# Weight-stationary matmuls widened to stream both halves of the split activations at once, with the PSUM pools regrouped to fit

A Trainium2 kernel in Tile, reviewed for correctness before it was run.

## The reference

~~~python
import math
import jax, jax.numpy as jnp
from jax import lax
import numpy as np
D_MODEL = 1024
BATCH = 1
SEQ = 256
DEPTH = 2
D_FF = 2816
D_POOL = 256
POOL_WINDOWS = (2, 4, 8, 16)
POOL_GROUP = D_POOL // len(POOL_WINDOWS)
D_CONV = 256
CONV_WIDTH = 3
NA_HEADS = 8
NA_HEAD_DIM = 64
D_NA = NA_HEADS * NA_HEAD_DIM
D_MIX = D_POOL + D_CONV + D_NA
GRID_W = 64
NA_ROWS = 8
NA_COLS = 16
D_IN = D_POOL + 3 * D_CONV + 3 * D_NA
ALPHA = (2.0 * DEPTH) ** 0.25
BETA = (8.0 * DEPTH) ** -0.25
LN_EPS = 1e-5
NEG_INF = -1e30
kernel_name = "hybrid_pool_conv_natten_encoder"
def layer_norm(x, g, b):
    xf = x.astype(jnp.float32)
    mu = jnp.mean(xf, axis=-1, keepdims=True)
    var = jnp.mean(jnp.square(xf - mu), axis=-1, keepdims=True)
    y = (xf - mu) * lax.rsqrt(var + LN_EPS)
    return (y * g.astype(jnp.float32) + b.astype(jnp.float32)).astype(x.dtype)
def swiglu(x, w_gate, w_up, w_down):
    return (jax.nn.silu(x @ w_gate) * (x @ w_up)) @ w_down
def pool_mixer(u, pool_w, pool_scale):
    bsz, s, _ = u.shape
    ng = len(POOL_WINDOWS)
    uf = u.astype(jnp.float32).reshape(bsz, s, ng, POOL_GROUP)
    cs = jnp.concatenate([jnp.zeros((bsz, 1, ng, POOL_GROUP), jnp.float32),
                          jnp.cumsum(uf, axis=1)], axis=1)
    t = jnp.arange(s)
    outs = []
    for g, w in enumerate(POOL_WINDOWS):
        lo = jnp.clip(t - w // 2, 0, s)
        hi = jnp.clip(t - w // 2 + w, 0, s)
        cnt = (hi - lo).astype(jnp.float32)[None, :, None]
        mean = (cs[:, hi, g] - cs[:, lo, g]) / cnt
        outs.append(mean - uf[:, :, g])
    p = jnp.stack(outs, axis=2).astype(u.dtype)
    y = jnp.einsum('bsgc,gcd->bsgd', p, pool_w) * pool_scale.reshape(ng, POOL_GROUP)
    return y.reshape(bsz, s, D_POOL)
def gated_conv_mixer(gate_b, gate_c, h, conv_w):
    z = gate_c * h
    zp = jnp.pad(z, ((0, 0), (1, 1), (0, 0)))
    y = conv_w[0] * zp[:, :-2] + conv_w[1] * zp[:, 1:-1] + conv_w[2] * zp[:, 2:]
    return gate_b * y
def neighbourhood_attention(q, k, v, rpb):
    bsz, s, _ = q.shape
    rows = s // GRID_W
    kr = min(NA_ROWS, rows)
    shp = (bsz, rows, GRID_W, NA_HEADS, NA_HEAD_DIM)
    q, k, v = q.reshape(shp), k.reshape(shp), v.reshape(shp)
    r = jnp.arange(rows)
    row_start = jnp.clip(r - kr // 2, 0, rows - kr)
    row_idx = row_start[:, None] + jnp.arange(kr)[None, :]
    kb = k[:, row_idx]
    vb = v[:, row_idx]
    c = jnp.arange(GRID_W)
    col_start = jnp.clip(c - NA_COLS // 2, 0, GRID_W - NA_COLS)
    col_valid = (c[None, :] >= col_start[:, None]) & (c[None, :] < col_start[:, None] + NA_COLS)
    dr = row_idx - r[:, None] + (NA_ROWS - 1)
    dc = jnp.clip(c[None, :] - c[:, None], -(NA_COLS - 1), NA_COLS - 1) + (NA_COLS - 1)
    bias = rpb[:, dr[:, None, :, None], dc[None, :, None, :]]
    scores = jnp.einsum('brqhd,brikhd->bhrqik', q, kb).astype(jnp.float32) * (NA_HEAD_DIM ** -0.5)
    scores = scores + bias.astype(jnp.float32)
    scores = jnp.where(col_valid[:, None, :], scores, NEG_INF)
    p = jax.nn.softmax(scores, axis=(-2, -1)).astype(v.dtype)
    o = jnp.einsum('bhrqik,brikhd->brqhd', p, vb)
    return o.reshape(bsz, s, D_NA)
def setup_inputs(seed: int = 0) -> dict:
    key = jax.random.key(seed)
    ks = jax.random.split(key, 16)
    L, D, F = DEPTH, D_MODEL, D_FF
    nrm = lambda k, shp: jax.random.normal(k, shp, jnp.float32)
    x = nrm(ks[0], (BATCH, SEQ, D))
    ffn1_w_gate = nrm(ks[1], (L, D, F)) * D ** -0.5
    ffn1_w_up = nrm(ks[2], (L, D, F)) * D ** -0.5
    ffn1_w_down = nrm(ks[3], (L, F, D)) * (BETA * F ** -0.5)
    ffn2_w_gate = nrm(ks[4], (L, D, F)) * D ** -0.5
    ffn2_w_up = nrm(ks[5], (L, D, F)) * D ** -0.5
    ffn2_w_down = nrm(ks[6], (L, F, D)) * (BETA * F ** -0.5)
    col_scale = jnp.concatenate([
        jnp.ones((D_POOL + 2 * D_CONV,), jnp.float32),
        jnp.full((D_CONV,), BETA, jnp.float32),
        jnp.ones((2 * D_NA,), jnp.float32),
        jnp.full((D_NA,), BETA, jnp.float32)])
    w_in = nrm(ks[7], (L, D, D_IN)) * D ** -0.5 * col_scale
    pool_w = nrm(ks[8], (L, len(POOL_WINDOWS), POOL_GROUP, POOL_GROUP)) * POOL_GROUP ** -0.5
    pool_scale = 1.0 + 0.1 * nrm(ks[9], (L, D_POOL))
    conv_w = nrm(ks[10], (L, CONV_WIDTH, D_CONV)) * CONV_WIDTH ** -0.5
    rpb = 0.02 * nrm(ks[11], (L, NA_HEADS, 2 * NA_ROWS - 1, 2 * NA_COLS - 1))
    w_out = nrm(ks[12], (L, D_MIX, D)) * (BETA * D_MIX ** -0.5)
    ln_g = 1.0 + 0.05 * nrm(ks[13], (L, 3, D))
    ln_b = 0.02 * nrm(ks[14], (L, 3, D))
    return {"x": x,
            "ffn1_w_gate": ffn1_w_gate, "ffn1_w_up": ffn1_w_up, "ffn1_w_down": ffn1_w_down,
            "ffn2_w_gate": ffn2_w_gate, "ffn2_w_up": ffn2_w_up, "ffn2_w_down": ffn2_w_down,
            "w_in": w_in, "pool_w": pool_w, "pool_scale": pool_scale, "conv_w": conv_w,
            "rpb": rpb, "w_out": w_out, "ln_g": ln_g, "ln_b": ln_b}
def reference(x, ffn1_w_gate, ffn1_w_up, ffn1_w_down, ffn2_w_gate, ffn2_w_up, ffn2_w_down,
              w_in, pool_w, pool_scale, conv_w, rpb, w_out, ln_g, ln_b):
    splits = np.cumsum([D_POOL, D_CONV, D_CONV, D_CONV, D_NA, D_NA])
    for l in range(DEPTH):
        x = layer_norm(ALPHA * x + 0.5 * swiglu(x, ffn1_w_gate[l], ffn1_w_up[l], ffn1_w_down[l]),
                       ln_g[l, 0], ln_b[l, 0])
        proj = x @ w_in[l]
        u, gb, gc, h, q, k, v = jnp.split(proj, splits, axis=-1)
        y_a = pool_mixer(u, pool_w[l], pool_scale[l])
        y_b = gated_conv_mixer(gb, gc, h, conv_w[l])
        y_c = neighbourhood_attention(q, k, v, rpb[l])
        y = jnp.concatenate([y_a, y_b, y_c], axis=-1) @ w_out[l]
        x = layer_norm(ALPHA * x + y, ln_g[l, 1], ln_b[l, 1])
        x = layer_norm(ALPHA * x + 0.5 * swiglu(x, ffn2_w_gate[l], ffn2_w_up[l], ffn2_w_down[l]),
                       ln_g[l, 2], ln_b[l, 2])
    return x
_drawn_inputs = setup_inputs
def setup_inputs(seed=0):
    import zlib
    import numpy as np
    out = dict(_drawn_inputs(seed))
    spreads = {}
    factors = {'pool_scale': 2.667, 'rpb': 64.0}
    for name, (base, spread) in spreads.items():
        noise = np.random.default_rng([zlib.crc32(name.encode()), seed]).standard_normal(out[name].shape)
        drawn = base * np.exp(spread * noise) if base else spread * noise
        out[name] = __import__('jax').numpy.asarray(drawn.astype(out[name].dtype))
    for name, factor in factors.items():
        out[name] = (out[name] * factor).astype(out[name].dtype)
    return out
~~~

## The kernel before

This version passed the check below.

~~~python
import math
from contextlib import ExitStack
import concourse.bass as bass
import concourse.tile as tile
from concourse import mybir
from concourse.masks import make_identity
from concourse._compat import with_exitstack
F32 = mybir.dt.float32
F32R = mybir.dt.float32r
AF = mybir.ActivationFunctionType
ALU = mybir.AluOpType
AX = mybir.AxisListType
PSUM = bass.MemoryType.PSUM
P = 128
SEQ = 256
NT = SEQ // P
D = 1024
KC = D // P
DFF = 2816
DEPTH = 2
HEADS = 8
HD = 64
GRID = 64
ROWS = SEQ // GRID
NA_COLS = 16
WINDOWS = (2, 4, 8, 16)
PADL = 8
ALPHA = (2.0 * DEPTH) ** 0.25
EPS = 1e-5
NEG = -1e30
QB = GRID // 2
KW = QB + NA_COLS // 2
KOFF = GRID - KW
WIN = KW + NA_COLS // 2
TABW = WIN + QB - 1
TAB0 = QB - NA_COLS // 2
W_SLOTS = 24
RAW_SLOTS = 4
PZ = 4
ORDER = (0, 1, 4, 5, 6, 7, 2, 3)
_BACC = {"dynamic_dma_scratch_size": 1024}
X1_AT = 4
X1_TR = 3
LN_TR = (4.5, 7.2)
GB_AT = 14.0
H_TR = 4.1
U_TR = 2.6
POOL_AT = 16.0
A_S = 1.5
A_STEP = 0.8
A_NORM = 2.6
A_TR = 1.2
A_PV = 1.4
MM512 = 0.218
MM256 = 0.1095
class Pacer:
    def __init__(self, units, load):
        self.clock = 0.0
        self.hooks = []
        self.count = 0
        self.plan = units
        self.load = load
        self.next = 0
        self.live = {}
        self.limit = W_SLOTS // 2
        self.stop = len(units)
    def at(self, delay, tag, fn):
        self.hooks.append((self.clock + delay, self.count, tag, fn))
        self.count += 1
    def run(self, due):
        while True:
            found = sorted((h for h in self.hooks if due(h)), key=lambda h: (h[0], h[1]))
            if not found:
                return
            self.hooks.remove(found[0])
            found[0][3]()
    def step(self, us):
        self.clock += us
        self.run(lambda h: h[0] <= self.clock)
        self.pump(1)
    def need(self, tag):
        self.run(lambda h: h[2] == tag)
    def emit(self):
        key, src, shape = self.plan[self.next]
        self.next += 1
        self.live[key] = self.load(src, shape)
    def pump(self, most):
        while most and self.next < self.stop and len(self.live) < self.limit:
            self.emit()
            most -= 1
    def get(self, key):
        while key not in self.live:
            assert len(self.live) < self.limit, (key, list(self.live))
            self.emit()
        return self.live[key]
    def free(self, key):
        del self.live[key]
@with_exitstack
def encoder_kernel(
    ctx: ExitStack,
    tc: tile.TileContext,
    x, f1g, f1u, f1d, f2g, f2u, f2d,
    w_in, pool_w, pool_scale, conv_w, rpb, w_out, ln_g, ln_b,
    out,
):
    nc = tc.nc
    PE, ACT, DVE, POOL, SP = nc.tensor, nc.scalar, nc.vector, nc.gpsimd, nc.sync
    cp = ctx.enter_context(tc.tile_pool(name="cp", bufs=1))
    rawp = ctx.enter_context(tc.tile_pool(name="rawp", bufs=RAW_SLOTS))
    wp = ctx.enter_context(tc.tile_pool(name="wp", bufs=W_SLOTS))
    hp = ctx.enter_context(tc.tile_pool(name="hp", bufs=6))
    xp = ctx.enter_context(tc.tile_pool(name="xp", bufs=1))
    tp = ctx.enter_context(tc.tile_pool(name="tp", bufs=5))
    ap_ = ctx.enter_context(tc.tile_pool(name="ap", bufs=6))
    bp = ctx.enter_context(tc.tile_pool(name="bp", bufs=1))
    sp = ctx.enter_context(tc.tile_pool(name="sp", bufs=4))
    ps_acc = ctx.enter_context(tc.tile_pool(name="ps_acc", bufs=4, space=PSUM))
    ps_mm = ctx.enter_context(tc.tile_pool(name="ps_mm", bufs=4, space=PSUM))
    ctx.enter_context(tc.manual_schedule(engines={PE.engine, ACT.engine, DVE.engine, POOL.engine, SP.engine}))
    counter = [0]
    def nm(s):
        counter[0] += 1
        return f"{s}_{counter[0]}"
    def f32(t):
        return t.bitcast(F32)
    def dram(ap, offset, dims):
        return bass.AP(tensor=ap.tensor, offset=ap.offset + offset, ap=dims)
    def mirrored(v):
        dims = [list(d) for d in v.ap]
        step, n = dims[-1]
        dims[-1] = [-step, n]
        return bass.AP(tensor=v.tensor, offset=v.offset + (n - 1) * step, ap=dims)
    def halves(n):
        return [slice(i * n // 2, (i + 1) * n // 2) for i in range(2)]
    def bank(tag="mm"):
        pool = ps_mm if tag == "mm" else ps_acc
        return pool.tile([P, 512], F32, tag=tag, name=nm(tag))
    def unit_tiles(shape):
        raw = rawp.tile([P, 1024], F32, tag="raw", name=nm("raw"))
        hi = wp.tile([P, 1024], F32R, tag="w", name=nm("whi"))
        lo = wp.tile([P, 1024], F32R, tag="w", name=nm("wlo"))
        return [t.rearrange("p (a b) -> p a b", a=shape[0]) for t in (raw, hi, lo)]
    def split(raw, hi, lo):
        ACT.copy(hi, raw)
        DVE.tensor_tensor(lo, raw, f32(hi), ALU.subtract)
    def load(src, shape):
        raw, hi, lo = unit_tiles(shape)
        SP.dma_start(raw, src)
        split(raw, hi, lo)
        return hi, lo
    def col_units(key, w, c0, cols):
        k = 1024 // cols
        return [
            (
                (*key, i),
                w[i * k * P : (i + 1) * k * P, c0 : c0 + cols].rearrange("(k p) c -> p k c", p=P),
                (k, cols),
            )
            for i in range(KC // k)
        ]
    def row_unit(key, w, f):
        return [((*key, f), w[f * P : (f + 1) * P, :].rearrange("p (a b) -> p a b", a=2), (2, 512))]
    NCH = DFF // P
    NPAIR = NCH // 2
    TAIL = 3
    def behind(p):
        return [q for q in ([0, 1] if p == 2 else [p - 1]) if q < NPAIR - TAIL]
    def ffn_plan(key, wg, wu, wd):
        units = col_units((*key, "g", 0), wg, 0, 512) + col_units((*key, "u", 0), wu, 0, 512)
        for p in range(2, NPAIR):
            units += col_units((*key, "g", p), wg, p * 256, 256)
            units += col_units((*key, "u", p), wu, p * 256, 256)
            for q in behind(p):
                units += row_unit((*key, "d"), wd, 2 * q) + row_unit((*key, "d"), wd, 2 * q + 1)
        for f in range(2 * (NPAIR - TAIL), NCH):
            units += row_unit((*key, "d"), wd, f)
        return units
    PROJ = {"q0": 1024, "k0": 1536, "q1": 1280, "k1": 1792, "gc": 512, "h": 768}
    def mixer_plan(key, wi, wo):
        units = col_units((*key, "v"), wi, 2048, 512) + col_units((*key, "ug"), wi, 0, 512)
        for name, c0 in PROJ.items():
            units += col_units((*key, name), wi, c0, 256)
        for c in ORDER:
            units += row_unit((*key, "o"), wo, c)
        return units
    units, starts = [], [0]
    for l in range(DEPTH):
        for part in (
            ffn_plan((l, 0), f1g[l], f1u[l], f1d[l]),
            mixer_plan((l, 1), w_in[l], w_out[l]),
            ffn_plan((l, 2), f2g[l], f2u[l], f2d[l]),
        ):
            units += part
            starts.append(len(units))
    pc = Pacer(units, load)
    xs = [xp.tile([P, D], F32, tag=f"x{t}", name=nm("x")) for t in range(NT)]
    def load_x(t, h):
        SP.dma_start(xs[t][:, halves(D)[h]], x[0, t * P : (t + 1) * P, halves(D)[h]])
    key0, src0, shape0 = units[0]
    first = unit_tiles(shape0)
    for h in range(2):
        load_x(0, h)
        SP.dma_start(first[0][:, h], src0[:, h])
    ident = cp.tile([P, P], F32, tag="ident", name="ident")
    make_identity(nc, ident)
    half_t = cp.tile([P, 1], F32, tag="half", name="half_t")
    POOL.memset(half_t, -0.5)
    def new_xT():
        hi = xp.tile([P, KC, SEQ], F32R, tag="xhi", name=nm("xhi"))
        lo = xp.tile([P, KC, SEQ], F32R, tag="xlo", name=nm("xlo"))
        return hi, lo
    def transpose_x(t, half, xT):
        ts = slice(t * P, (t + 1) * P)
        tr = bank().rearrange("p (a b) -> p a b", a=4)
        for j in range(4):
            kc = half * 4 + j
            PE.transpose(tr[:, j, :], xs[t][:, kc * P : (kc + 1) * P], ident)
        ks = slice(half * 4, half * 4 + 4)
        ACT.copy(xT[0][:, ks, ts], tr)
        DVE.tensor_tensor(xT[1][:, ks, ts], tr, f32(xT[0][:, ks, ts]), ALU.subtract)
    def x_stat(ps, key, cols, t, xT, free):
        k = 1024 // cols
        ts = slice(t * P, (t + 1) * P)
        for i in range(KC // k):
            x_stat_unit(ps, key, i, cols, ts, xT)
            if free:
                pc.free((*key, i))
            if i < KC // k - 1:
                pc.step(3 * k * MM512)
    def x_stat_unit(ps, key, i, cols, ts, xT):
        k = 1024 // cols
        hi, lo = pc.get((*key, i))
        for j in range(k):
            kc = i * k + j
            PE.matmul(ps, xT[0][:, kc, ts], hi[:, j, :], start=(kc == 0), stop=False)
            PE.matmul(ps, xT[1][:, kc, ts], hi[:, j, :], start=False, stop=False)
            PE.matmul(ps, xT[0][:, kc, ts], lo[:, j, :], start=False, stop=(kc == KC - 1))
    def w_stat(ps, key, xT):
        for ft in range(2):
            c = slice(ft * P, (ft + 1) * P)
            for i in range(2):
                hi, lo = pc.get((*key, i))
                for j in range(4):
                    kc = i * 4 + j
                    o = ps[:, ft * SEQ : (ft + 1) * SEQ]
                    PE.matmul(o, hi[:, j, c], xT[0][:, kc, :], start=(kc == 0), stop=False)
                    PE.matmul(o, hi[:, j, c], xT[1][:, kc, :], start=False, stop=False)
                    PE.matmul(o, lo[:, j, c], xT[0][:, kc, :], start=False, stop=(kc == KC - 1))
                if ft == 1:
                    pc.free((*key, i))
                if ft == 0 or i == 0:
                    pc.step(12 * MM256)
    def r_stat(ps, key, act, t, n, first, last):
        hi, lo = pc.get(key)
        ts = slice(t * P, (t + 1) * P)
        PE.matmul(ps, act[0][:, ts], hi[:, n, :], start=first, stop=False)
        PE.matmul(ps, act[1][:, ts], hi[:, n, :], start=False, stop=False)
        PE.matmul(ps, act[0][:, ts], lo[:, n, :], start=False, stop=last)
    gbs = []
    def load_gb(l, i):
        g = xp.tile([P, D], F32, tag="lng", name=nm("lng"))
        b = xp.tile([P, D], F32, tag="lnb", name=nm("lnb"))
        SP.dma_start(g, dram(ln_g, (l * 3 + i) * D, [[0, P], [1, D]]))
        SP.dma_start(b, dram(ln_b, (l * 3 + i) * D, [[0, P], [1, D]]))
        gbs.append((g, b))
    hs = halves(D)
    def ln_stats(t, n, acc, stats):
        xt = xs[t][:, hs[n]]
        DVE.scalar_tensor_tensor(xt, xt, ALPHA, acc, ALU.mult, ALU.add)
        DVE.bn_stats(stats[:, n, :], xt)
    def ln_rest(t, stats, store):
        g, b = gbs[-1]
        xt = xs[t]
        mv = sp.tile([P, 2], F32, tag="mv", name=nm("mv"))
        rs = sp.tile([P, 1], F32, tag="rs", name=nm("rs"))
        DVE.bn_aggr(mv, stats.rearrange("p a b -> p (a b)"))
        POOL.tensor_scalar(rs, mv[:, 1:2], EPS, None, ALU.add)
        POOL.tensor_tensor(rs, rs, half_t, ALU.pow)
        for h in range(2):
            DVE.scalar_tensor_tensor(xt[:, hs[h]], xt[:, hs[h]], mv[:, 0:1], g[:, hs[h]], ALU.subtract, ALU.mult)
        for c in hs:
            DVE.scalar_tensor_tensor(xt[:, c], xt[:, c], rs[:, 0:1], b[:, c], ALU.mult, ALU.add)
            if store:
                SP.dma_start(out[0, t * P : (t + 1) * P, c], xt[:, c])
    def finish(keys, act, acc, last_key, next_gb, store, stop):
        nT = None if store else new_xT()
        for t in range(NT):
            stats = sp.tile([P, 2, 6], F32, tag="stats", name=nm("stats"))
            by_half = t == 0 or store
            if not by_half:
                pc.stop = stop
            for c in keys[:2] if by_half else keys:
                for n in range(2):
                    r_stat(acc[t][n], c, act(c), t, n, False, c == last_key)
                    if t == 1 and n == 1:
                        pc.free(c)
                    pc.step(3 * MM512)
            for n in range(2):
                for c in keys[2:] if by_half else ():
                    r_stat(acc[t][n], c, act(c), t, n, False, c == last_key)
                    if t == 1 and n == 1:
                        pc.free(c)
                    if n == 0 or c != last_key:
                        pc.step(3 * MM512)
                    else:
                        pc.clock += 3 * MM512
                ln_stats(t, n, acc[t][n], stats)
            ln_rest(t, stats, store)
            pc.stop = len(units)
            if not store:
                for h in range(2):
                    pc.at(LN_TR[t] + 0.6 * h, f"x{t}", lambda t=t, h=h: transpose_x(t, h, nT))
        if next_gb:
            pc.at(GB_AT, "gb", lambda: load_gb(*next_gb))
        return nT
    def new_h():
        return hp.tile([P, 2, 2, SEQ], F32R, tag="h", name=nm("hT"))
    def silu(gate):
        sg = tp.tile([P, 512], F32, tag="t", name=nm("sg"))
        ACT.activation(sg, gate, AF.Silu)
        return sg
    def gated(up, sg):
        hf = tp.tile([P, 512], F32, tag="t", name=nm("hf"))
        DVE.scalar_tensor_tensor(hf, up, 0.5, sg, ALU.mult, ALU.mult)
        return hf
    def ffn(key, xT, next_gb, stop, store=False):
        hts = {0: new_h(), 1: new_h()}
        def gated_transposed(t, gate, up):
            hf = gated(up, gate[0])
            def tr_():
                tr = bank().rearrange("p (a b) -> p a b", a=4)
                for j in range(4):
                    PE.transpose(tr[:, j, :], hf[:, j * P : (j + 1) * P], ident)
                ts = slice(t * P, (t + 1) * P)
                for q in range(2):
                    src = tr[:, 2 * q : 2 * q + 2, :]
                    ACT.copy(hts[q][:, 0, :, ts], src)
                    DVE.tensor_tensor(hts[q][:, 1, :, ts], src, f32(hts[q][:, 0, :, ts]), ALU.subtract)
            pc.at(H_TR, "h", tr_)
        gk, uk = (*key, "g", 0), (*key, "u", 0)
        if key == (0, 0):
            for h in range(2):
                transpose_x(0, h, xT)
                split(*[f[:, h] for f in first])
            pc.live[key0] = first[1:]
            pc.next = 1
            pc.pump(X1_AT - 1)
            for h in range(2):
                load_x(1, h)
            res = []
            for k in (gk, uk):
                ps = [bank() for _ in range(NT)]
                seq = [(i, t) for i in range(4) for t in range(NT)]
                if k is gk:
                    seq = [(i, 0) for i in range(X1_AT)] + [(i, 1) for i in range(X1_AT)] + seq[2 * X1_AT :]
                for at, (i, t) in enumerate(seq):
                    if k is gk and at == X1_TR:
                        for h in range(2):
                            transpose_x(1, h, xT)
                    x_stat_unit(ps[t], k, i, 512, slice(t * P, (t + 1) * P), xT)
                    if t == 1:
                        pc.free((*k, i))
                    if not (k is gk and t == 0 and i < X1_AT):
                        pc.step(6 * MM512)
                res.append([silu(p) for p in ps] if k is gk else ps)
            for t in range(NT):
                gated_transposed(t, (res[0][t],), res[1][t])
            pc.step(0)
        else:
            for t in range(NT):
                pc.need(f"x{t}")
                gate = bank()
                x_stat(gate, gk, 512, t, xT, t == 1)
                sg = silu(gate)
                pc.step(6 * MM512)
                up = bank()
                x_stat(up, uk, 512, t, xT, t == 1)
                gated_transposed(t, (sg,), up)
                pc.step(6 * MM512)
        acc = [[None, None], [None, None]]
        def act(k):
            f = k[-1]
            return [hts[f // 2][:, i, f % 2, :] for i in range(2)]
        for p in range(2, NPAIR):
            gate = bank()
            w_stat(gate, (*key, "g", p), xT)
            sg = silu(gate)
            pc.step(12 * MM256)
            up = bank()
            w_stat(up, (*key, "u", p), xT)
            hT = hts[p] = new_h()
            hf = gated(up, sg).rearrange("p (a b) -> p a b", a=2)
            ACT.copy(hT[:, 0], hf)
            DVE.tensor_tensor(hT[:, 1], hf, f32(hT[:, 0]), ALU.subtract)
            pc.step(12 * MM256)
            pc.need("h")
            for q in behind(p):
                for f in (2 * q, 2 * q + 1):
                    k = (*key, "d", f)
                    for t in range(NT):
                        for n in range(2):
                            if acc[t][n] is None:
                                acc[t][n] = bank("acc")
                            r_stat(acc[t][n], k, act(k), t, n, f == 0, False)
                        if t == 1:
                            pc.free(k)
                        pc.step(6 * MM512)
        keys = [(*key, "d", f) for f in range(2 * (NPAIR - TAIL), NCH)]
        return finish(keys, act, acc, keys[-1], next_gb, store, stop)
    consts = {}
    def setup():
        icnt = cp.tile([P, 2, SEQ], F32, tag="icnt", name="icnt")
        for g, w in enumerate(WINDOWS):
            ps_, j = (g % 2) * 64, g // 2
            region = icnt[ps_ : ps_ + 64, j, :]
            POOL.memset(region, 1.0 / w)
            for t in list(range(w // 2)) + list(range(SEQ - w // 2 + 1, SEQ)):
                cnt = min(t - w // 2 + w, SEQ) - max(t - w // 2, 0)
                POOL.memset(icnt[ps_ : ps_ + 64, j, t : t + 1], 1.0 / cnt)
        mask = cp.tile([P, 2, KW], F32, tag="mask", name="mask")
        POOL.memset(mask, 0.0)
        half = NA_COLS // 2
        for r in range(ROWS):
            for b in range(2):
                m = mask[r * QB : (r + 1) * QB, b, :]
                off = b * KOFF - b * QB - (QB - 1)
                low = m if b == 0 else m[:, 0 : GRID - NA_COLS - KOFF]
                n = low.shape[-1]
                POOL.affine_select(
                    out=low, in_=low, pattern=[[1, n]], compare_op=ALU.is_ge, fill=NEG,
                    base=off + half, channel_multiplier=1,
                )
                k0 = NA_COLS if b == 0 else 0
                high = m[:, k0:KW]
                POOL.affine_select(
                    out=high, in_=high, pattern=[[-1, KW - k0]], compare_op=ALU.is_ge, fill=NEG,
                    base=half - 1 - off - k0, channel_multiplier=-1,
                )
        pw = cp.tile([P, DEPTH, 2, P], F32, tag="pw", name="pw")
        POOL.memset(pw, 0.0)
        rows = cp.tile([16, P], F32, tag="rows", name="rows")
        for l in range(DEPTH):
            for e in range(2):
                for j in range(2):
                    SP.dma_start(
                        pw[e * 64 : (e + 1) * 64, l, j, e * 64 : (e + 1) * 64], pool_w[l, 2 * j + e, :, :]
                    )
        SP.dma_start(rows[0:12, :], conv_w.rearrange("l w (t p) -> (l w t) p", p=P))
        SP.dma_start(rows[12:16, :], pool_scale.rearrange("l (t p) -> (l t) p", p=P))
        cw = cp.tile([P, 16], F32, tag="cw", name="cw")
        def columns():
            trp = bank()[:, 0:16]
            PE.transpose(trp, rows, ident[0:16, 0:16])
            DVE.tensor_copy(cw, trp)
        pc.at(30, "cw", columns)
        tab = ap_.tile([P, 7 * TABW], F32, tag="a", name="tab")
        tabv = tab[0:16, :].rearrange("p (a b) -> p a b", a=7)
        POOL.memset(tab[0:16, :], 0.0)
        SP.dma_start(
            tabv[:, :, TAB0 : TAB0 + 2 * NA_COLS - 1],
            rpb.rearrange("l h r c -> (l h) r c")[:, 4:11, :],
        )
        tabs = []
        for r in range(ROWS):
            dt_ = tc.dram_tile([DEPTH * HEADS, ROWS, TABW], F32, name=f"tab{r}")
            pc.at(20 + 2 * r, "tab", lambda r=r, dt_=dt_: SP.dma_start(dt_, tabv[:, ROWS - 1 - r : 2 * ROWS - 1 - r, :]))
            tabs.append(dt_)
        pz = []
        for i in range(PZ):
            z = cp.tile([P, 2, ROWS, GRID], F32, tag=f"pz{i}", name=f"pz{i}")
            POOL.memset(z, 0.0)
            pz.append(z)
        consts.update(pz=pz, npz=0)
        consts.update(icnt=icnt, mask=mask, pw=pw, cw=cw, tabs=tabs)
    def load_bias(l, q):
        n = 4 * ROWS
        rv = bp.tile([P, n, WIN], F32, tag="rbias", name=nm("rbias"))
        for r in range(ROWS):
            SP.dma_start(
                rv[r * QB : (r + 1) * QB, :, :],
                dram(consts["tabs"][r], (l * HEADS + 4 * q) * ROWS * TABW, [[1, QB], [TABW, n], [1, WIN]]),
            )
        bias = bp.tile([P, 2, n, KW], F32, tag="bias", name=nm("bias"))
        for b in range(2):
            sh = (WIN - KW) * (1 - b)
            POOL.tensor_tensor(
                bias[:, b], rv[:, :, sh : sh + KW],
                consts["mask"][:, b : b + 1, :].to_broadcast([P, n, KW]), ALU.add,
            )
        return bias
    def mixers(l, xT, next_gb, stop):
        key = (l, 1)
        icnt, pw, cw = consts["icnt"], consts["pw"], consts["cw"]
        ys = [None] * 4
        def new_y(i):
            ys[i] = hp.tile([P, 2, 2, SEQ], F32R, tag="h", name=nm("yT"))
        v = hp.tile([P, NT, 512], F32, tag="h", name=nm("v"))
        U = ap_.tile([P, 2, SEQ + 2 * PADL], F32, tag="a", name=nm("U"))
        GB = ap_.tile([P, 2, SEQ], F32, tag="a", name=nm("GB"))
        POOL.memset(U[:, :, 0:PADL], 0.0)
        POOL.memset(U[:, :, PADL + SEQ :], 0.0)
        biases = {0: load_bias(l, 0)}
        def pool_means():
            S2 = ap_.tile([P, 2, 272], F32, tag="a", name=nm("S2"))
            POOL.tensor_tensor(S2[:, :, 1:272], U[:, :, 0:271], U[:, :, 1:272], ALU.add)
            S4 = ap_.tile([P, 2, 272], F32, tag="a", name=nm("S4"))
            POOL.tensor_tensor(S4[:, :, 2:271], S2[:, :, 1:270], S2[:, :, 3:272], ALU.add)
            S8 = ap_.tile([P, 2, 272], F32, tag="a", name=nm("S8"))
            POOL.tensor_tensor(S8[:, 0, 4:269], S4[:, 1, 2:267], S4[:, 1, 6:271], ALU.add)
            POOL.tensor_tensor(S8[64:, 1, 8:265], S8[64:, 0, 4:261], S8[64:, 0, 12:269], ALU.add)
            wn = slice(PADL, PADL + SEQ)
            pT = ap_.tile([P, 2, SEQ], F32, tag="a", name=nm("pT"))
            POOL.tensor_tensor(pT[0:64, 0, :], S2[0:64, 0, wn], icnt[0:64, 0, :], ALU.mult)
            POOL.tensor_tensor(pT[64:, 0, :], S4[64:, 0, wn], icnt[64:, 0, :], ALU.mult)
            POOL.tensor_tensor(pT[0:64, 1, :], S8[0:64, 0, wn], icnt[0:64, 1, :], ALU.mult)
            POOL.tensor_tensor(pT[64:, 1, :], S8[64:, 1, wn], icnt[64:, 1, :], ALU.mult)
            POOL.tensor_tensor(pT, pT, U[:, :, wn], ALU.subtract)
            def product():
                ps = bank().rearrange("p (a b) -> p a b", a=2)
                for j in range(2):
                    PE.matmul(ps[:, j, :], pw[:, l, j, :], pT[:, j, :], start=True, stop=True)
                ya = ap_.tile([P, 2, SEQ], F32, tag="a", name=nm("ya"))
                for j in range(2):
                    c = 12 + l * 2 + j
                    ACT.activation(ya[:, j, :], ps[:, j, :], AF.Copy, scale=cw[:, c : c + 1])
                new_y(0)
                ACT.copy(ys[0][:, 0], ya)
                DVE.tensor_tensor(ys[0][:, 1], ya, f32(ys[0][:, 0]), ALU.subtract)
            pc.at(POOL_AT, "ya", product)
        for t in range(NT):
            pc.need(f"x{t}")
            pv = bank()
            x_stat(pv, (*key, "v"), 512, t, xT, t == 1)
            ACT.copy(v[:, t, :], pv)
            pc.step(6 * MM512)
            pu = bank()
            x_stat(pu, (*key, "ug"), 512, t, xT, t == 1)
            un = tp.tile([P, 512], F32, tag="t", name=nm("un"))
            ACT.copy(un, pu)
            def spread(t=t, un=un):
                tr = bank().rearrange("p (a b) -> p a b", a=4)
                for j in range(4):
                    PE.transpose(tr[:, j, :], un[:, j * P : (j + 1) * P], ident)
                ACT.copy(U[:, :, PADL + t * P : PADL + (t + 1) * P], tr[:, 0:2, :])
                DVE.tensor_copy(GB[:, :, t * P : (t + 1) * P], tr[:, 2:4, :])
                if t == 1:
                    pool_means()
            pc.at(U_TR, "u", spread)
            pc.step(6 * MM512)
        def proj(name):
            ps = bank()
            w_stat(ps, (*key, name), xT)
            return ps.rearrange("p (a b) -> p a b", a=2)
        def conv_mixer(z):
            s = ap_.tile([P, 2, SEQ], F32, tag="a", name=nm("cs"))
            for j in range(2):
                tap = [cw[:, (l * 3 + k) * 2 + j : (l * 3 + k) * 2 + j + 1] for k in range(3)]
                DVE.tensor_scalar(s[:, j, :], z[:, j, 0:SEQ], tap[0], None, ALU.mult)
                for k in (1, 2):
                    DVE.scalar_tensor_tensor(s[:, j, :], z[:, j, k : k + SEQ], tap[k], s[:, j, :], ALU.mult, ALU.add)
            DVE.tensor_tensor(s, s, GB, ALU.mult)
            new_y(1)
            ACT.copy(ys[1][:, 0], s)
            DVE.tensor_tensor(ys[1][:, 1], s, f32(ys[1][:, 0]), ALU.subtract)
        def attention(j, qT, kT, q):
            st = {}
            new = [consts["pz"][(consts["npz"] + e) % PZ] for e in range(2)]
            consts["npz"] += 2
            tag = f"a{q}"
            def inner(z, b):
                return z[:, b, :, b * KOFF : b * KOFF + KW]
            def scores():
                S = [bank("acc")[:, 0 : 2 * ROWS * KW].rearrange("p (b n) -> p b n", b=2) for _ in range(2)]
                kv = kT.rearrange("p j (r c) -> p j r c", c=GRID)
                for b in range(2):
                    for e in range(2):
                        pr = slice(e * 64, e * 64 + 64)
                        PE.matmul(
                            S[e][:, b, :], qT[pr, j, b, :], kv[pr, j, :, b * KOFF : b * KOFF + KW],
                            start=True, stop=True,
                        )
                st["sm"] = []
                for e in range(2):
                    hh = 2 * j + e
                    Sb = tp.tile([P, 2, ROWS * KW], F32, tag="t", name=nm("Sb"))
                    bv = biases[q][:, :, hh * ROWS : (hh + 1) * ROWS, :].rearrange("p b i k -> p b (i k)")
                    DVE.tensor_tensor(Sb, S[e], bv, ALU.add)
                    mx = sp.tile([P, 2], F32, tag="mx", name=nm("mx"))
                    DVE.tensor_reduce(mx, Sb, AX.X, ALU.max, negate=True)
                    sm = sp.tile([P, 2], F32, tag="sm", name=nm("sm"))
                    for b in range(2):
                        ACT.activation(
                            inner(new[e], b), Sb[:, b, :].rearrange("p (i k) -> p i k", k=KW),
                            AF.Exp, bias=mx[:, b : b + 1], accum_out=sm[:, b : b + 1],
                        )
                    st["sm"].append(sm)
                pc.at(A_NORM, tag, normalise)
            def normalise():
                for e in range(2):
                    sm = st["sm"][e]
                    DVE.reciprocal(sm, sm)
                    for b in range(2):
                        DVE.tensor_scalar(inner(new[e], b), inner(new[e], b), sm[:, b : b + 1], None, ALU.mult)
                pc.at(A_TR, tag, transposed)
            def transposed():
                st["PT"] = []
                for e in range(2):
                    tr = bank().rearrange("p (a b) -> p a b", a=2)
                    for kc in range(2):
                        for b in range(2):
                            PE.transpose(
                                tr[:, kc, b * P : (b + 1) * P],
                                new[e][:, b, 2 * kc : 2 * kc + 2, :].rearrange("p r c -> p (r c)"), ident,
                            )
                    t_ = tp.tile([P, 2, SEQ], F32, tag="t", name=nm("PT"))
                    ACT.copy(t_, tr)
                    st["PT"].append(t_)
                pc.at(A_PV, tag, weighted)
            def weighted():
                po = bank()[:, 0:SEQ].rearrange("p (b r c) -> p b r c", b=2, r=ROWS)
                for kc in range(2):
                    for e in range(2):
                        c0 = (4 * q + 2 * j + e) * HD
                        PE.matmul(
                            po[e * 64 : e * 64 + 64], v[:, kc, c0 : c0 + HD], st["PT"][e][:, kc, :],
                            start=(kc == 0), stop=(kc == 1),
                        )
                if ys[2 + q] is None:
                    new_y(2 + q)
                y = ys[2 + q]
                for b in range(2):
                    src = mirrored(po[:, b])
                    dst = [
                        y[:, i, j, :].rearrange("p (r c) -> p r c", c=GRID)[:, :, b * QB : (b + 1) * QB]
                        for i in range(2)
                    ]
                    ACT.copy(dst[0], src)
                    DVE.tensor_tensor(dst[1], src, f32(dst[0]), ALU.subtract)
            return scores
        def qk(q):
            pq = proj(f"q{q}")
            qT = hp.tile([P, 2, 2, P], F32, tag="qk", bufs=4, name=nm("qT"))
            for j in range(2):
                for b in range(2):
                    src = mirrored(pq[:, j, :].rearrange("p (r c) -> p r c", c=GRID)[:, :, b * QB : (b + 1) * QB])
                    ACT.mul(qT[:, j, b, :].rearrange("p (r c) -> p r c", c=QB), src, HD ** -0.5)
            pc.step(12 * MM256)
            pk = proj(f"k{q}")
            kT = hp.tile([P, 2, SEQ], F32, tag="qk", bufs=4, name=nm("kT"))
            ACT.copy(kT, pk)
            first = attention(0, qT, kT, q)
            second = attention(1, qT, kT, q)
            pc.at(A_S, f"a{q}", first)
            pc.at(A_S + A_STEP, f"a{q}", second)
            pc.step(12 * MM256)
        qk(0)
        pc.at(A_S + A_STEP + 2, "bias1", lambda: biases.update({1: load_bias(l, 1)}))
        qk(1)
        p_ = proj("gc")
        gc = ap_.tile([P, 2, SEQ], F32, tag="a", name=nm("gc"))
        ACT.copy(gc, p_)
        pc.step(12 * MM256)
        p_ = proj("h")
        z = ap_.tile([P, 2, SEQ + 2], F32, tag="a", name=nm("z"))
        POOL.memset(z[:, :, 0:1], 0.0)
        POOL.memset(z[:, :, SEQ + 1 :], 0.0)
        DVE.tensor_tensor(z[:, :, 1 : SEQ + 1], p_, gc, ALU.mult)
        conv_mixer(z)
        pc.step(12 * MM256)
        acc = [[None, None], [None, None]]
        def act(k):
            c = k[-1]
            return [ys[c // 2][:, i, c % 2, :] for i in range(2)]
        keys = [(*key, "o", c) for c in ORDER]
        pc.need("ya")
        pc.need("a0")
        for k in keys[:2]:
            for t in range(NT):
                for n in range(2):
                    if acc[t][n] is None:
                        acc[t][n] = bank("acc")
                    r_stat(acc[t][n], k, act(k), t, n, k == keys[0], False)
                if t == 1:
                    pc.free(k)
                pc.step(6 * MM512)
        pc.need("a1")
        return finish(keys[2:], act, acc, keys[-1], next_gb, False, stop)
    pc.at(20, "gb", lambda: load_gb(0, 0))
    pc.at(24, "setup", setup)
    xT = new_xT()
    order = [(l, i) for l in range(DEPTH) for i in range(3)] + [None]
    for i, (l, part) in enumerate(order[:-1]):
        nxt = order[i + 1]
        if part == 1:
            xT = mixers(l, xT, nxt, starts[i + 1] + 8)
        else:
            xT = ffn((l, part), xT, nxt, starts[i + 1] + 8, store=nxt is None)
_INS = [
    "x", "ffn1_w_gate", "ffn1_w_up", "ffn1_w_down", "ffn2_w_gate", "ffn2_w_up", "ffn2_w_down",
    "w_in", "pool_w", "pool_scale", "conv_w", "rpb", "w_out", "ln_g", "ln_b",
]
_OUTS = [((1, SEQ, D), "float32")]
def kernel(**inputs):
    import numpy as _np
    import concourse.bacc as _bacc
    import concourse.tile as _tile
    from concourse import mybir as _mybir
    from concourse.bass_utils import run_bass_kernel_spmd as _run
    nc = _bacc.Bacc("TRN2", target_bir_lowering=False, num_devices=1, **_BACC)
    arrays, args = {}, []
    for name in _INS:
        a = _np.ascontiguousarray(inputs[name])
        arrays[f"in_{name}_dram"] = a
        args.append(nc.dram_tensor(f"in_{name}_dram", a.shape, _mybir.dt.from_np(a.dtype), kind="ExternalInput").ap())
    for i, (shape, dtype) in enumerate(_OUTS):
        dt = _mybir.dt.from_np(_np.dtype(dtype))
        args.append(nc.dram_tensor(f"out_{i}_dram", shape, dt, kind="ExternalOutput").ap())
    with _tile.TileContext(nc) as tc:
        encoder_kernel(tc, *args)
    r = _run(nc, [arrays], core_ids=[0])
    got = tuple(r.results[0][f"out_{i}_dram"] for i in range(len(_OUTS)))
    return got[0]
~~~

## The change

The weight-stationary projections multiply each `hi` weight block by the `hi` and `lo` halves of the activations. Keeping both halves in one `xT` tile lets a single 512-column matmul do this, so each K-chunk needs two matmuls instead of three. The `lo` product lands in its own half of a PSUM bank, and `lower` plus one vector add folds it back in. PSUM is regrouped into four single banks and two double-bank tiles, and the pacing constant becomes `MM768`.

~~~diff
--- before.py
+++ after.py
@@ -51,9 +51,9 @@
 A_NORM = 2.6
 A_TR = 1.2
 A_PV = 1.4
 MM512 = 0.218
-MM256 = 0.1095
+MM768 = 0.347
 class Pacer:
     def __init__(self, units, load):
         self.clock = 0.0
         self.hooks = []
@@ -113,10 +113,10 @@
     tp = ctx.enter_context(tc.tile_pool(name="tp", bufs=5))
     ap_ = ctx.enter_context(tc.tile_pool(name="ap", bufs=6))
     bp = ctx.enter_context(tc.tile_pool(name="bp", bufs=1))
     sp = ctx.enter_context(tc.tile_pool(name="sp", bufs=4))
-    ps_acc = ctx.enter_context(tc.tile_pool(name="ps_acc", bufs=4, space=PSUM))
-    ps_mm = ctx.enter_context(tc.tile_pool(name="ps_mm", bufs=4, space=PSUM))
+    ps_one = ctx.enter_context(tc.tile_pool(name="ps_one", bufs=4, space=PSUM))
+    ps_two = ctx.enter_context(tc.tile_pool(name="ps_two", bufs=2, space=PSUM))
     ctx.enter_context(tc.manual_schedule(engines={PE.engine, ACT.engine, DVE.engine, POOL.engine, SP.engine}))
     counter = [0]
     def nm(s):
         counter[0] += 1
@@ -131,11 +131,12 @@
         dims[-1] = [-step, n]
         return bass.AP(tensor=v.tensor, offset=v.offset + (n - 1) * step, ap=dims)
     def halves(n):
         return [slice(i * n // 2, (i + 1) * n // 2) for i in range(2)]
-    def bank(tag="mm"):
-        pool = ps_mm if tag == "mm" else ps_acc
-        return pool.tile([P, 512], F32, tag=tag, name=nm(tag))
+    def bank(tag="acc"):
+        return ps_one.tile([P, 512], F32, tag="acc", name=nm(tag))
+    def banks():
+        return ps_two.tile([P, 2, 2, SEQ], F32, tag="mm", name=nm("mm"))
     def unit_tiles(shape):
         raw = rawp.tile([P, 1024], F32, tag="raw", name=nm("raw"))
         hi = wp.tile([P, 1024], F32R, tag="w", name=nm("whi"))
         lo = wp.tile([P, 1024], F32R, tag="w", name=nm("wlo"))
@@ -205,11 +206,10 @@
     make_identity(nc, ident)
     half_t = cp.tile([P, 1], F32, tag="half", name="half_t")
     POOL.memset(half_t, -0.5)
     def new_xT():
-        hi = xp.tile([P, KC, SEQ], F32R, tag="xhi", name=nm("xhi"))
-        lo = xp.tile([P, KC, SEQ], F32R, tag="xlo", name=nm("xlo"))
-        return hi, lo
+        both = xp.tile([P, 2, KC, SEQ], F32R, tag="xT", name=nm("xT"))
+        return both[:, 0], both[:, 1], both
     def transpose_x(t, half, xT):
         ts = slice(t * P, (t + 1) * P)
         tr = bank().rearrange("p (a b) -> p a b", a=4)
         for j in range(4):
@@ -241,16 +241,24 @@
             for i in range(2):
                 hi, lo = pc.get((*key, i))
                 for j in range(4):
                     kc = i * 4 + j
-                    o = ps[:, ft * SEQ : (ft + 1) * SEQ]
-                    PE.matmul(o, hi[:, j, c], xT[0][:, kc, :], start=(kc == 0), stop=False)
-                    PE.matmul(o, hi[:, j, c], xT[1][:, kc, :], start=False, stop=False)
-                    PE.matmul(o, lo[:, j, c], xT[0][:, kc, :], start=False, stop=(kc == KC - 1))
+                    PE.matmul(
+                        ps[:, ft], hi[:, j, c], xT[2][:, :, kc, :],
+                        start=(kc == 0), stop=False, skip_group_check=True,
+                    )
+                    PE.matmul(
+                        ps[:, ft, 0], lo[:, j, c], xT[0][:, kc, :],
+                        start=False, stop=(kc == KC - 1), skip_group_check=True,
+                    )
                 if ft == 1:
                     pc.free((*key, i))
                 if ft == 0 or i == 0:
-                    pc.step(12 * MM256)
+                    pc.step(4 * MM768)
+    def lower(ps, scale=1.0):
+        t = tp.tile([P, 2, SEQ], F32, tag="t", name=nm("lw"))
+        ACT.activation(t, ps[:, :, 1], AF.Copy, scale=scale)
+        return t
     def r_stat(ps, key, act, t, n, first, last):
         hi, lo = pc.get(key)
         ts = slice(t * P, (t + 1) * P)
         PE.matmul(ps, act[0][:, ts], hi[:, n, :], start=first, stop=False)
@@ -381,19 +389,23 @@
         def act(k):
             f = k[-1]
             return [hts[f // 2][:, i, f % 2, :] for i in range(2)]
         for p in range(2, NPAIR):
-            gate = bank()
+            gate = banks()
             w_stat(gate, (*key, "g", p), xT)
-            sg = silu(gate)
-            pc.step(12 * MM256)
-            up = bank()
+            sg = lower(gate)
+            DVE.tensor_tensor(sg, gate[:, :, 0], sg, ALU.add)
+            ACT.activation(sg, sg, AF.Silu)
+            pc.step(4 * MM768)
+            up = banks()
             w_stat(up, (*key, "u", p), xT)
             hT = hts[p] = new_h()
-            hf = gated(up, sg).rearrange("p (a b) -> p a b", a=2)
+            hf = lower(up, 0.5)
+            DVE.scalar_tensor_tensor(hf, up[:, :, 0], 0.5, hf, ALU.mult, ALU.add)
+            DVE.tensor_tensor(hf, hf, sg, ALU.mult)
             ACT.copy(hT[:, 0], hf)
             DVE.tensor_tensor(hT[:, 1], hf, f32(hT[:, 0]), ALU.subtract)
-            pc.step(12 * MM256)
+            pc.step(4 * MM768)
             pc.need("h")
             for q in behind(p):
                 for f in (2 * q, 2 * q + 1):
                     k = (*key, "d", f)
@@ -547,11 +559,11 @@
                     pool_means()
             pc.at(U_TR, "u", spread)
             pc.step(6 * MM512)
         def proj(name):
-            ps = bank()
+            ps = banks()
             w_stat(ps, (*key, name), xT)
-            return ps.rearrange("p (a b) -> p a b", a=2)
+            return ps
         def conv_mixer(z):
             s = ap_.tile([P, 2, SEQ], F32, tag="a", name=nm("cs"))
             for j in range(2):
                 tap = [cw[:, (l * 3 + k) * 2 + j : (l * 3 + k) * 2 + j + 1] for k in range(3)]
@@ -638,36 +650,42 @@
                     DVE.tensor_tensor(dst[1], src, f32(dst[0]), ALU.subtract)
             return scores
         def qk(q):
             pq = proj(f"q{q}")
+            ql = lower(pq, HD ** -0.5)
             qT = hp.tile([P, 2, 2, P], F32, tag="qk", bufs=4, name=nm("qT"))
+            DVE.scalar_tensor_tensor(ql, pq[:, :, 0], HD ** -0.5, ql, ALU.mult, ALU.add)
             for j in range(2):
                 for b in range(2):
-                    src = mirrored(pq[:, j, :].rearrange("p (r c) -> p r c", c=GRID)[:, :, b * QB : (b + 1) * QB])
-                    ACT.mul(qT[:, j, b, :].rearrange("p (r c) -> p r c", c=QB), src, HD ** -0.5)
-            pc.step(12 * MM256)
+                    src = mirrored(ql[:, j, :].rearrange("p (r c) -> p r c", c=GRID)[:, :, b * QB : (b + 1) * QB])
+                    ACT.copy(qT[:, j, b, :].rearrange("p (r c) -> p r c", c=QB), src)
+            pc.step(4 * MM768)
             pk = proj(f"k{q}")
             kT = hp.tile([P, 2, SEQ], F32, tag="qk", bufs=4, name=nm("kT"))
-            ACT.copy(kT, pk)
+            kl = lower(pk)
+            DVE.tensor_tensor(kT, pk[:, :, 0], kl, ALU.add)
             first = attention(0, qT, kT, q)
             second = attention(1, qT, kT, q)
             pc.at(A_S, f"a{q}", first)
             pc.at(A_S + A_STEP, f"a{q}", second)
-            pc.step(12 * MM256)
+            pc.step(4 * MM768)
         qk(0)
         pc.at(A_S + A_STEP + 2, "bias1", lambda: biases.update({1: load_bias(l, 1)}))
         qk(1)
         p_ = proj("gc")
         gc = ap_.tile([P, 2, SEQ], F32, tag="a", name=nm("gc"))
-        ACT.copy(gc, p_)
-        pc.step(12 * MM256)
+        gl = lower(p_)
+        DVE.tensor_tensor(gc, p_[:, :, 0], gl, ALU.add)
+        pc.step(4 * MM768)
         p_ = proj("h")
+        hl = lower(p_)
         z = ap_.tile([P, 2, SEQ + 2], F32, tag="a", name=nm("z"))
         POOL.memset(z[:, :, 0:1], 0.0)
         POOL.memset(z[:, :, SEQ + 1 :], 0.0)
-        DVE.tensor_tensor(z[:, :, 1 : SEQ + 1], p_, gc, ALU.mult)
+        DVE.tensor_tensor(hl, p_[:, :, 0], hl, ALU.add)
+        DVE.tensor_tensor(z[:, :, 1 : SEQ + 1], hl, gc, ALU.mult)
         conv_mixer(z)
-        pc.step(12 * MM256)
+        pc.step(4 * MM768)
         acc = [[None, None], [None, None]]
         def act(k):
             c = k[-1]
             return [ys[c // 2][:, i, c % 2, :] for i in range(2)]
~~~

## The check

The check is the build for the chip, then a run in the instruction-level simulator with its race detector on. The run must end, and the outputs must be finite and agree with the reference within bounds. The ways it can end:

A. it passes
B. a data race: two accesses to the same memory (SBUF, PSUM or DRAM) that nothing orders, a PSUM bank conflict among them
C. a semaphore race: a wait that different increments can meet, or an increment or clear that is not ordered with a wait and can change what the wait sees
D. deadlock or hang: instructions wait on each other for ever, whether the build finds the cycle, the simulator stops, or the run times out
E. NaN or inf turns up in an output or on the way
F. wrong values: finite, but they differ from the reference by more than the check allows
G. a read of memory that was never written or still holds another tile's data, or an access out of bounds
H. the build refuses the kernel: no space, an operand or instruction that the hardware rules do not allow, or a check of the builder such as low-precision accumulation
I. the chip stops the program with an error

## The review, before the run

**PSUM capacity.** `ps_one` holds 4 × 2 KiB. `ps_two` holds 2 tiles of `[P, 2, 2, SEQ]` fp32, which is 4 KiB or two banks each. That makes exactly eight banks, so the space fits.

**PSUM slot lifetimes: least trusted.** Previously `bank()` drew from `ps_mm`, and only `bank("acc")` drew from `ps_acc`. Now every call returns `ps_one.tile([P, 512], F32, tag="acc", ...)`, so transposes and accumulators share four slots. In an FFN, `acc[t][n]` takes all four at p=2 and keeps them until `ln_stats` in `finish`. Any `bank()` traced inside that window is a fifth tile.

Candidates for that fifth tile:
- The `h` transposes are safe: `pc.need("h")` runs before the accumulators are allocated.
- `transpose_x(0, ...)` in `finish` is safe: `ln_stats` for t=0 has already consumed two accumulators.
- Attention q=1 in the mixer is safe. Its hooks start at A_S=1.5 and `weighted` fires about 9.7 us after scheduling. Nine steps of 1.388 us (12.5 us) pass before `acc` is allocated.
- `product` is safe: `pc.need("ya")` precedes the accumulators.
- `columns` is not safe. It calls `trp = bank()[:, 0:16]` from `pc.at(30, "cw", columns)`, registered inside `setup`.

Clock for `columns` in `ffn((0, 0))`:
- The first gate and up advance 4 + 8 steps of 1.308, reaching 15.70.
- The w_stat steps are 1.388, so `setup` (due at 24) fires at 24.02. That makes `cw` due at 54.02.
- p=2 projections end at 26.80. The accumulators are then allocated, and eight steps of 1.308 reach 37.26.
- p=3 takes 8 × 1.388 plus 4 × 1.308, reaching 53.60.
- The first step of p=4 reaches 54.99, so `columns` fires there, inside the gate `w_stat`.

At that point all four accumulators are live, with down-projection chunks up to f=21 still to come. `manual_schedule` fixes PE order. `PE.transpose(trp, rows, ...)` therefore waits for an accumulator slot, while the accumulator's remaining matmuls sit behind that transpose on PE. The `ln_stats` reads that would release the slot depend on those matmuls. This is a cycle, and no timing change in hardware can break it. In the old version `trp` came from the separate `mm` slots.

**Accumulation.** The first wide matmul has `start=(kc == 0)` and writes all 512 columns of the bank `ps[:, ft]`. The `lo` matmul then adds into `ps[:, ft, 0]` with `start=False`. The Trainium skill's "PSUM — Partial Sum Buffer" says `first_mm` clears one bank per written quadrant. The two `ft` groups sit in different banks, so neither clears the other. The lower half never receives a `stop`, but that page says the last flag has no observable effect, and the group check is skipped.

**Shapes.** `xT[2][:, :, kc, :]` is `[P, 2, 256]` and matches `ps[:, ft]`; N=512 is legal. `both` has the same bytes as the former `xhi` plus `xlo`.

**Numerics.** Gate is hi + lo before Silu. Up is 0.5·hi + 0.5·lo, then times `sg`. q is scaled once on each half. All match the old sums up to rounding.

**Vector operands.** Each new add takes one PSUM input and one SBUF input, within the one-PSUM-input limit.

**`tp` slots (5).** The four `PT` tiles can be live together with one `lower` tile, which is five. Each `lower` result is consumed before the next step, so this holds.

**`ps_two` slots (2).** Each double tile is read by `lower` and one vector op before the third is written. These reads do not depend on later PE work.

**Races.** Tile derives the dependencies from the tile accesses, and nothing here bypasses it.

Chances: A 5%, B 1%, C 0%, D 88%, E 0%, F 1%, G 1%, H 4%, I 0%.

Forecast: D

## The result

The version deadlocked.

~~~text
DeadlockException: Deadlock detected!
Tile acc_139_826 (needed by I-827, InstMatmult from kernel.py::465) is waiting for a slot of tag 'acc' of pool 'ps_one' (bufs=4); all of that tag's slots are held by acc_100_604, acc_101_608, acc_102_612, acc_99_600.
Tile whi_141_846 (needed by I-849, InstTensorCopy from kernel.py::145) is waiting for a slot of tag 'w' of pool 'wp' (bufs=24); all of that tag's slots are held by whi_104_617, whi_107_635, whi_110_653, whi_113_671, whi_117_702, whi_121_720, whi_125_753, whi_130_775, whi_133_794, whi_136_812, whi_92_574, whi_97_595, wlo_105_618, wlo_108_636, wlo_111_654, wlo_114_672, wlo_118_703, wlo_122_721, wlo_126_754, wlo_131_776, wlo_134_795, wlo_137_813, wlo_93_575, wlo_98_596.
Tile raw_156_933 (needed by I-936, InstDMACopy from kernel.py::149) is waiting for a slot of tag 'raw' of pool 'rawp' (bufs=4); all of that tag's slots are held by raw_140_845, raw_144_863, raw_148_894, raw_153_915.
If the tiles on a line above must be live at the same time, raise bufs= for their tag or give some of them another tag.
  line 736, in kernel: with _tile.TileContext(nc) as tc:
~~~

## The repair

A later version passed the same check. Against the failing version:

~~~diff
--- before.py
+++ after.py
@@ -136,6 +136,8 @@
         return ps_one.tile([P, 512], F32, tag="acc", name=nm(tag))
     def banks():
         return ps_two.tile([P, 2, 2, SEQ], F32, tag="mm", name=nm("mm"))
+    def apart(two):
+        return two.rearrange("p a b c -> p a (b c)")
     def unit_tiles(shape):
         raw = rawp.tile([P, 1024], F32, tag="raw", name=nm("raw"))
         hi = wp.tile([P, 1024], F32R, tag="w", name=nm("whi"))
@@ -356,8 +358,9 @@
             for h in range(2):
                 load_x(1, h)
             res = []
-            for k in (gk, uk):
-                ps = [bank() for _ in range(NT)]
+            both = [apart(banks()) for _ in range(NT)]
+            for which, k in enumerate((gk, uk)):
+                ps = [b[:, which] for b in both]
                 seq = [(i, t) for i in range(4) for t in range(NT)]
                 if k is gk:
                     seq = [(i, 0) for i in range(X1_AT)] + [(i, 1) for i in range(X1_AT)] + seq[2 * X1_AT :]
@@ -377,11 +380,11 @@
         else:
             for t in range(NT):
                 pc.need(f"x{t}")
-                gate = bank()
+                both = apart(banks())
+                gate, up = both[:, 0], both[:, 1]
                 x_stat(gate, gk, 512, t, xT, t == 1)
                 sg = silu(gate)
                 pc.step(6 * MM512)
-                up = bank()
                 x_stat(up, uk, 512, t, xT, t == 1)
                 gated_transposed(t, (sg,), up)
                 pc.step(6 * MM512)
@@ -464,7 +467,7 @@
             trp = bank()[:, 0:16]
             PE.transpose(trp, rows, ident[0:16, 0:16])
             DVE.tensor_copy(cw, trp)
-        pc.at(30, "cw", columns)
+        consts["columns"] = columns
         tab = ap_.tile([P, 7 * TABW], F32, tag="a", name="tab")
         tabv = tab[0:16, :].rearrange("p (a b) -> p a b", a=7)
         POOL.memset(tab[0:16, :], 0.0)
@@ -512,6 +515,8 @@
         POOL.memset(U[:, :, 0:PADL], 0.0)
         POOL.memset(U[:, :, PADL + SEQ :], 0.0)
         biases = {0: load_bias(l, 0)}
+        if l == 0:
+            pc.at(POOL_AT - 4, "cw", consts["columns"])
         def pool_means():
             S2 = ap_.tile([P, 2, 272], F32, tag="a", name=nm("S2"))
             POOL.tensor_tensor(S2[:, :, 1:272], U[:, :, 0:271], U[:, :, 1:272], ALU.add)
@@ -541,11 +546,11 @@
             pc.at(POOL_AT, "ya", product)
         for t in range(NT):
             pc.need(f"x{t}")
-            pv = bank()
+            both = apart(banks())
+            pv, pu = both[:, 0], both[:, 1]
             x_stat(pv, (*key, "v"), 512, t, xT, t == 1)
             ACT.copy(v[:, t, :], pv)
             pc.step(6 * MM512)
-            pu = bank()
             x_stat(pu, (*key, "ug"), 512, t, xT, t == 1)
             un = tp.tile([P, 512], F32, tag="t", name=nm("un"))
             ACT.copy(un, pu)
@@ -690,8 +695,8 @@
             c = k[-1]
             return [ys[c // 2][:, i, c % 2, :] for i in range(2)]
         keys = [(*key, "o", c) for c in ORDER]
-        pc.need("ya")
-        pc.need("a0")
+        for tag in ("ya", "a0", "a1"):
+            pc.need(tag)
         for k in keys[:2]:
             for t in range(NT):
                 for n in range(2):
@@ -701,7 +706,6 @@
                 if t == 1:
                     pc.free(k)
                 pc.step(6 * MM512)
-        pc.need("a1")
         return finish(keys[2:], act, acc, keys[-1], next_gb, False, stop)
     pc.at(20, "gb", lambda: load_gb(0, 0))
     pc.at(24, "setup", setup)
~~~

## Which parts matter

Each of these was run through the same check:

- only the part of the repair at lines 139 to 139 (from `def unit_tiles(shape):`) of the failing version: deadlocked, as before
- only the part of the repair at lines 693 to 704 (from `pc.need("ya")`) of the failing version: deadlocked, as before
- the repair without its part at lines 515 to 515 (from `def pool_means():`) of the failing version: was refused by the build ("  line 738, in kernel: with _tile.TileContext(nc) as tc:")
- the repair without its part at lines 544 to 548 (from `pv = bank()`) of the failing version: passed the check
- the repair without its part at lines 693 to 704 (from `pc.need("ya")`) of the failing version: passed the check

## Why

**The fault.** The change made every `bank()` call return a tile of tag `acc` from `ps_one`, which has four slots. Before, transposes came from `ps_mm`, and only `bank("acc")` drew on `ps_acc`. The lines `acc[t][n] = bank("acc")` in `ffn` take four slots. They hold them until `ln_stats` reads the sums in `finish`. A `bank()` traced between those points is a fifth tile.

**Which call it is.** The blocked instruction is at kernel.py line 465. The repair's hunk starts at line 464 with `trp = bank()[:, 0:16]`, so 465 is `PE.transpose(trp, rows, ident[0:16, 0:16])` in `columns`.

**When it fires.** In `ffn((0, 0))` the gate and up projections take 12 steps of 1.308, reaching 15.70. Six steps of 1.388 reach 24.02, where `setup` runs and books `pc.at(30, "cw", columns)` for 54.02. p=2 ends its projections at 26.80 and its down chunks at 37.26. p=3 ends at 53.60. The first step of p=4 reaches 54.99 and fires `columns`.

The tool's numbers agree:
- Holders 600, 604, 608 and 612 are four apart: a tile and the three matmuls of `r_stat`, so they are the p=2 accumulators.
- Unit `whi_136_812` is the last load of p=3. Next come `wlo` 813, three load instructions, the p=4 gate tile at 817 and eight matmuls of the first `w_stat` block, 818 to 825. Then come `acc_139_826` and I-827.

**The cycle, in code order.**
1. The holders are first written at p=2. By the end of p=3 they have received f=0 to 5.
2. The waiter, I-827, is written in the p=4 gate.
3. The holders' matmuls for f=6 to 21, and the `ln_stats` reads that would free them, come later.

PE is in `manual_schedule`, so those matmuls stand behind I-827. I-827 waits for the holders, and the holders wait for I-827.

The `w` and `raw` lines of the report are consequences. `whi_141_846` needs a weight slot whose readers are PE matmuls behind I-827. `raw_156` waits behind loads whose split cannot run.

**The repair.** The cure is `consts["columns"] = columns` together with `pc.at(POOL_AT - 4, "cw", consts["columns"])` in the first mixer. The hook is due 12 after the mixer begins. The v and ug loop alone lasts 16 × 1.308 = 20.9, and the `w_out` accumulators come later still. The transpose therefore runs when no long-lived accumulator holds the pool. That removes the cycle, and `cw` is still ready before `product` and `conv_mixer` read it.

**What the runs decide.**
- Without the hook at line 515 the build refused the kernel. `columns` is then never called, so `cw` has no writer; the printed message does not state the reason.
- Without the mixer's `banks()` change (544 to 548) it passed, so that part is not needed.
- Without the earlier `need("a1")` (693 to 704) it passed, and that part alone still deadlocked.
- Adding `apart` alone still deadlocked.

**Not settled.** No run shown drops only the `banks()` change inside `ffn`, and it is not in the cycle above. No run shown keeps only the two `columns` edits. From the code they would be the smallest repair; this was not run.

## On a chip

No chip run is in question: the build raised `DeadlockException` while closing `TileContext`, so no program came out. This rests on the tool message and the code; the Trainium skill's "TensorE: Matmul & The Clock Gate" adds that matmuls stay in program order, so the engine would not move the later accumulator matmuls ahead of the blocked transpose.

## The review in hindsight

The forecast and the cause were right. The deciding step was to list `bank()` calls that might fall while four accumulators were live, to settle most of them by a `need` call, an earlier release or step counts, and to run the pacer's clock for `columns`. That gave "The first step of p=4 reaches 54.99, so `columns` fires there, inside the gate `w_stat`." The tool's line 465 and its tile numbers confirm that place exactly.

The review also called the q=1 attention hooks safe by step counts. The run without lines 693 to 704 of the repair passed, which bears this out.

One closing line was wrong, though harmless: "Each `lower` result is consumed before the next step". In `ffn`, `sg = lower(gate)` is still needed by `DVE.tensor_tensor(hf, hf, sg, ALU.mult)`, after `pc.step(4 * MM768)` and all the steps of the `up` projection. The `tp` count should have included it across those steps. The repair leaves these lines unchanged and passes, so five slots are enough.

## What to carry to other kernels

When two tile pools are merged, list every tile that stays live for a long stretch, then every other tile of that tag whose first write falls inside the stretch. If the long-lived tiles fill all the slots and their release needs work that stands behind the short-lived tile's first write in a fixed engine order, that short-lived tile closes a cycle. Deferred hooks need this check most, because their place in the instruction order comes from clock arithmetic and not from where they are written. When the short-lived work is moved to a point where the slots are free, check that its inputs are written before that point and its readers come after it, and count the slots again there.
